# A change to a kernel

A Trainium2 kernel in raw Bass. Each change is traced through the code before it is run; then its result is given, and at the end why.

## The inputs

From the reference program:

~~~python
D_MODEL = 1024
BATCH = 1
SEQ = 512
DEPTH = 1
DEC_BATCH = 8
DEC_SEQ = 8
PAST_LEN = 4096
PAGE_SIZE = 128
BRANCH_W = 512
CHUNK = 128
GM_GROUPS = 8
GM_HD = BRANCH_W // GM_GROUPS
RW_HEADS = 8
RW_HD = BRANCH_W // RW_HEADS
RW_W_LORA = 64
RW_A_LORA = 64
RW_G_LORA = 128
RW_COLS = 3 * BRANCH_W + RW_W_LORA + RW_A_LORA + RW_G_LORA
XA_HEADS = 4
XA_HD = BRANCH_W // XA_HEADS
N_MEM = 256
N_BRANCH = 3
IN_COLS = 2 * BRANCH_W + RW_COLS + BRANCH_W + N_BRANCH * D_MODEL
IN_SPLITS = (BRANCH_W, 2 * BRANCH_W, 2 * BRANCH_W + RW_COLS, 3 * BRANCH_W + RW_COLS)
RW_SPLITS = (BRANCH_W, 2 * BRANCH_W, 3 * BRANCH_W, 3 * BRANCH_W + RW_W_LORA,
             3 * BRANCH_W + RW_W_LORA + RW_A_LORA)
N_GROUPS = 4
EXP_PER_GROUP = 8
EXP_TOPK = 2
EXP_FF = 512
RMS_EPS = 1e-6
LN_EPS = 1e-5
GN_EPS = 64e-5
kernel_name = "hybrid_gmlp_rwkv7_memxattn_hiermoe_step"
~~~

The reference program's inputs, by name, type and shape:

~~~text
x_prompt: float32 [1, 512, 1024]
x_sample: float32 [8, 8, 1024]
state_rwkv_S: float32 [1, 8, 8, 64, 64]
state_rwkv_shift: float32 [1, 8, 1792]
cache_mem_k: float32 [1, 8, 256, 4, 128]
cache_mem_v: float32 [1, 8, 256, 4, 128]
mem_prompt: float32 [1, 256, 1024]
norm1_g: float32 [1, 1024]
w_in: float32 [1, 1024, 6400]
gate_b: float32 [1, 3072]
gm_ln_g: float32 [1, 512]
gm_ln_b: float32 [1, 512]
gm_ws: float32 [1, 8, 128, 128]
gm_bs: float32 [1, 8, 128]
rw_mu: float32 [1, 1792]
rw_w0: float32 [1, 512]
rw_w2: float32 [1, 64, 512]
rw_a0: float32 [1, 512]
rw_a2: float32 [1, 64, 512]
rw_g2: float32 [1, 128, 512]
rw_k_k: float32 [1, 512]
rw_k_a: float32 [1, 512]
rw_r_k: float32 [1, 8, 64]
rw_lnx_g: float32 [1, 512]
rw_lnx_b: float32 [1, 512]
xa_wk: float32 [1, 1024, 512]
xa_wv: float32 [1, 1024, 512]
w_branch: float32 [1, 3, 512, 1024]
w_out: float32 [1, 1024, 1024]
norm2_g: float32 [1, 1024]
rg_w: float32 [1, 1024, 4]
rg_b: float32 [1, 4]
re_w: float32 [1, 4, 1024, 8]
re_b: float32 [1, 4, 8]
e_wg: float32 [1, 4, 8, 1024, 512]
e_wu: float32 [1, 4, 8, 1024, 512]
e_wd: float32 [1, 4, 8, 512, 1024]
final_g: float32 [1024]
~~~

## The kernel

This version passes the check below. Parts that the changes do not touch are left out, as marked.

~~~python
from contextlib import ExitStack
import concourse.bass as bass
import concourse.mybir as mybir
import numpy as np
from concourse.alu_op_type import AluOpType as ALU
ACT = mybir.ActivationFunctionType
AX = mybir.AxisListType
F32 = mybir.dt.float32
F32R = mybir.dt.float32r
I32 = mybir.dt.int32
U32 = mybir.dt.uint32
D = 1024
KD = D // 128
SEQ = 512
DB, DS = 8, 8
NS = DB * DS
NT = SEQ + NS
W = 512
NB = W // 128
TILES = [(128 * t, 128) for t in range(SEQ // 128)] + [(SEQ, NS)]
C = 64
# ... lines 22 to 29 left out
NG, NE = 4, 8
EX = NG * NE
FF = 512
CAP = 64
# ... lines 34 to 46 left out
    def __init__(self, sem, names, ahead=0):
        self.sem, self.names, self.at, self.ahead = sem, list(names), {}, ahead
# ... lines 49 to 52 left out
    def done(self, instruction, name):
        assert self.names[self.next % len(self.names)] == name, (self.names[self.next % len(self.names)], name)
        self.next += 1
        instruction.then_inc(self.sem, 1)
    def wait(self, engine, name, i=0):
        value = i * len(self.names) + (self.ahead * len(self.names) + self.at[name])
        if isinstance(i, int):
            engine.wait_ge(self.sem, value)
        else:
            await_round(engine, self.sem, value)
# ... lines 63 to 66 left out
        self.engine, self.sem, self.base, self.n = engine, sem, 0, 0
# ... lines 68 to 80 left out
    def add(kind, src, width, parts, tiles=KD):
# ... lines 82 to 103 left out
def build(nc, x_prompt, x_sample, state_rwkv_S, state_rwkv_shift, cache_mem_k, cache_mem_v, mem_prompt,
# ... lines 105 to 110 left out
    with ctx:
# ... lines 112 to 117 left out
        def sb(name, shape, dtype=F32, at=None):
            n = 4
            for s in shape[1:]:
                n *= s
            return nc.alloc_sbuf_tensor_at(name, shape, dtype, offset=place(n) if at is None else at)
        def sem(name):
            return ctx.enter_context(nc.semaphore(name))
        banks8 = ctx.enter_context(nc.psum_tensor("bank", [128, 8, 512], F32))
        psum = [banks8[:, b, :] for b in range(8)]
# ... lines 127 to 137 left out
        ident = sb("ident", [128, 128])
        i64 = sb("i64", [128, 64])
        ones = sb("ones", [128, 128])
        before = sb("before", [128, 128])
# ... lines 142 to 157 left out
        wh_at, spare_at = place(24576), place(24576)
# ... lines 159 to 187 left out
        mix = [sb(f"mix{n}", [128, NT], F32, spare_at + 2304 * n) for n in range(2)]
        sig = [sb(f"sig{b}", [128, NT], F32, spare_at + 4608 + 2304 * b) for b in range(NB)]
        aa = [sb(f"aa{b}", [128, NT], F32, spare_at + 13824 + 2304 * b) for b in range(NB)]
        nrm = sb("nrm", [128, 5, 2 * NB], F32, spare_at + 23040)
        ends_p = sb("ends_p", [128, RB, 9], F32, spare_at + 23232)
        sq = [sb(f"sq{b}", [128, NT], F32, z + 2304 * b) for b in range(NB)]
        gnr = [sb(f"gnr{n}", [128, 2 + n, 2 * NB], F32, e1_at + 8192 + 128 * n) for n in range(2)]
        set_at = [wh_at, spare_at + 8192, spare_at, spare_at + 16384]
# ... lines 196 to 222 left out
        wsn = sb("wsn", [NS, GG, NS], F32, z3 + 28672)
        wst = sb("wst", [NS, GG, NS], F32, z3 + 30720)
# ... lines 225 to 230 left out
        mn = sb("mn", [128, 2, D], F32, spare_at + 9216)
        mth = sb("mth", [128, KD, NM], F32R, z3 + 18432)
        mtl = sb("mtl", [128, KD, NM], F32R, z3 + 26624)
        kvs = sb("kvs", [128, KVS, 2, W], F32, z3 + 18432)
        prm = sb("prm", [128, 2 * XH, NT], F32, z3)
        qm = sb("qm", [128, XH, NT], F32, spare_at)
# ... lines 237 to 244 left out
        SKT_BANK = [6, 2]
        assert z3 + 55424 <= 229368
        oh = sb("oh", [128, 3 * NB, NT], F32R, z3)
        ol = sb("ol", [128, 3 * NB, NT], F32R, z3 + 27648)
        mt = sb("mt", [128, KD, NT], F32, z)
        xsm = sb("xsm", [128, KD, 2 * NS], F32R, z + 18432)
        gate = [sb(f"gate{n}", [128, NT], F32, z + 18432 + 2304 * n) for n in range(2)]
        prod = sb("prod", [128, NT], F32, z + 18432 + 4608)
# ... lines 253 to 258 stand in the diff
        slots = [sb(f"slot{n}", [128, 4096], F32, at) for n, at in enumerate(slot_at)]
        x2 = sb("x2", [128, 5, D], F32, z3 + 36864)
        wr = sb("wr", [128, KD, NG + EX], F32, spare_at + 22528)
        rb = sb("rb", [128, NG + EX], F32, spare_at + 23680)
        hT = sb("hT", [128, 2, 4, 128], F32, z + 18432)
        sqj = sb("sqj", [128, 512], F32, z + 23040)
# ... lines 265 to 270 stand in the diff
            n = 4
            for s in shape[1:]:
                n *= s
            t = sb(name, shape, dtype, cu)
            cu += (n + 31) // 32 * 32
            return t
        lg8 = route_tile("lg8", [128, 5, 8])
# ... lines 278 to 305 left out
        ht = [sb(f"ht{n}", [128, 4, CAP], F32, z3 + 49152 + 1024 * n) for n in range(2)]
# ... lines 307 to 321 left out
        ssqp = route_tile("ssqp", [128, D // W, 5])
# ... lines 323 to 346 left out
        WIDE_BANK = {"u": [7, 6, 0, 1, 2], "v": [3, 4, 5, 7, 6], "wk": [0, 1], "wv": [4, 5], "out": [4, 5, 6, 7, 0]}
        kinds = [u[0] for u in units]
        first_unit = {k: kinds.index(k) for k in kinds}
# ... lines 350 to 355 left out
        slot_loaded = [sem(f"slot{n}_loaded") for n in range(4)]
        stored = sem("stored")
        pool_seq, act_seq, dve_seq = sem("pool_seq"), sem("act_seq"), sem("dve_seq")
        ident_ready, consts_ready = sem("ident_ready"), sem("consts_ready")
        Steps.constant = consts_ready
        hi_ready, lo_ready, unit_used = sem("hi_ready"), sem("lo_ready"), sem("unit_used")
        ones_ready = sem("ones_ready")
# ... lines 363 to 368 stand in the diff
        dve_u = Steps(sem("dve_u"), ["u", "v"])
        TG = [(t, g) for t in range(5) for g in range(2)]
        pe_n1 = Steps(sem("pe_n1"), [("turned", *tg) for tg in TG] + ["par"])
        def both(name, t):
            return [(name, t, 0), (name, t, 1)]
        act_n1 = Steps(sem("act_n1"), ["table", ("sq", 0), ("root", 0), ("sq", 1), ("root", 1)] + both("hi", 0)
                       + [("sq", 2), ("root", 2)] + both("hi", 1) + [("sq", 3), ("root", 3)] + both("hi", 2) + [("sq", 4), ("root", 4)]
# ... lines 376 to 385 left out
        act_r = Steps(sem("act_r"), [("t", 12), ("t", 13), "tanh", "gd"] + ZA[0:2] + [("t", 4), ("t", 5)] + ZA[2:6]
                      + [("sq", 0), ("sq", 1), ("t", 6), ("t", 7)] + ZA[6:8] + [("sq", 2), ("sq", 3), "root"]
# ... lines 388 to 395 left out
        PAIRS = [(SMP, 0), (1, 2), (3, 4), (5, 6), (7,)]
# ... lines 397 to 404 left out
        pe_c = [Steps(sem(f"pe_c{a}"), [x for c in lane[a] for x in [("m", c), ("mt", c), ("mk", c)]
                                        + [("level", c, n) for n in range(levels_of[c])]]) for a in range(2)]
        dve_c = [Steps(sem(f"dve_c{a}"), [x for c in lane[a] for x in [("m", c), ("mt", c), ("x0", c), ("mk", c)]
# ... lines 408 to 429 left out
        act_gn = Steps(sem("act_gn"), [("sq", 0), ("root", 0), ("affine", 0), ("sq", 1), ("sq", 2), "xsm", "roots",
                                       ("affine", 1), ("affine", 2)])
        dve_gn = Steps(sem("dve_gn"), [("centre", 0), ("bv", 0), ("var", 0), ("inverse", 0), ("bv", 1), ("unit", 0), ("add", 0), ("o", 0),
                                       ("centre", 1), ("bv", 2), ("centre", 2), "xsm", "vars", "inverses",
# ... lines 434 to 441 left out
        pe_g = Steps(sem("pe_g"), ["w0", "w1", "ws"] + [("s", t) for t in range(5)] + [("turned", t) for t in range(5)])
# ... lines 443 to 456 left out
        dve_x = Steps(sem("dve_x"), [("lo", *x) for x in MG] + ["qm", ("max", 0), ("max", 1), ("p", 0), ("max", 2), ("turned", 0), ("p", 1), ("max", 3),
                                                                   ("turned", 1), ("p", 2), ("turned", 2), ("p", 3), ("turned", 3)]
                      + [("skt", b) for b in range(DB)] + ["smax", "sp", "sturned"])
        act_m = Steps(sem("act_m"), [("oh", n) for n in range(3)] + [("mh", d) for d in range(KD)])
        dve_m = Steps(sem("dve_m"), [("ol", n) for n in range(3)] + [("ml", d) for d in range(KD)])
# ... lines 462 to 467 left out
        yb_loaded = [[sem(f"yb{t}_{k}_loaded") for k in range(2)] for t in range(5)]
        OUTS = D // W
        ROWS_STEPS = [[("turn", 0)], [("turn", 1), ("logits", 0)], [("turn", 2), ("logits", 1)], [("turn", 3), ("logits", 2)],
                      [("turn", 4), ("logits", 3)], [("logits", 4)]]
        pe_o = Steps(sem("pe_o"), [(x[0], c, *x[1:]) for c in range(OUTS) for x in
                                   [("part", 0), ("part", 1), ("part", 2)] + ROWS_STEPS[0] + [("part", 3)] + sum(ROWS_STEPS[1:], [])])
        act_o = Steps(sem("act_o"), [(w, c, t) for c in range(OUTS) for w, t in
                                     [("sq", 0), ("sq", 1), ("ht", 0), ("sq", 2), ("ht", 1), ("sq", 3), ("ht", 2), ("ht", 3),
                                      ("sq", 4), ("ht", 4)]])
        dve_o = Steps(sem("dve_o"), ["wr"] + [x for c in range(OUTS) for x in [("h", c, t) for t in range(5)] + ([("lg", c)] if c < OUTS - 1 else [])])
# ... lines 478 to 484 left out
        pe_m = Steps(sem("pe_m"), [x for e in range(EX + 1) for x in
                                   ([("t", 0)] if e == 0 else []) + ([("gh", e), ("gu", e)] if e < EX else []) + ([("t", e + 1)] if e + 1 < EX else [])
                                   + ([("d", e - 1)] if e else []) + ([("ht", e)] if e < EX else [])])
        act_e = Steps(sem("act_e"), [("silu", e) for e in range(EX)])
        dve_e = Steps(sem("dve_e"), [x for e in range(EX + 1) for x in ([("xs", 0)] if e == 0 else [])
                                     + ([("xs", e + 1)] if e + 1 < EX else []) + ([("h", e)] if e < EX else []) + ([("y", e - 1)] if e else [])
                                     + ([("ht", e)] if e < EX else [])])
        act_f = Steps(sem("act_f"), [("scaled", 0), ("scaled", 1)]
                      + [x for t in range(5) for x in ([("scaled", t + 2)] if t < 3 else []) + [("sq", t), ("root", t)]])
# ... lines 494 to 498 left out
        def moe_sp(sp):
# ... lines 500 to 533 left out
            for t, (t0, tn) in enumerate(TILES):
                for k in range(2):
                    sp.dma_start(yb[t][0:tn, D * k:D * k + D], y_d.rearrange("(n k) d -> n k d", k=2)[t0:t0 + tn, k, :])\
# ... lines 537 to 541 left out
            sp.dma_start(y_sample.rearrange("b t d -> (b t) d"), h[0:NS, 4, :]).then_inc(stored, 16)
            sp.wait_ge(stored, 16 * (6 + NB + 5))
        def idle_products(pe, bank, n):
            for _ in range(n):
                pe.matmul(psum[bank][:, 0:128], ones[:, :], before[:, :], start=True, stop=True)
        def expert_in(pe, out, x, wg, wu, part=range(KD)):
            for k in part:
                tok = x[:, k % 4, 64 * (k // 4):64 * (k // 4) + 64]
                pe.matmul(out[64:128, :], tok, wg[:, FF * k:FF * k + FF], start=(k == 0), stop=(k == KD - 1))
                mm = pe.matmul(out[0:64, :], tok, wu[:, FF * k:FF * k + FF], start=(k == 0), stop=(k == KD - 1))
            return mm
        def expert_out(pe, out, hidden, wd, part=range(4)):
            for f in part:
                for c in range(2):
                    mm = pe.matmul(out[64 * c:64 * c + 64, :], hidden[:, f, :], wd[:, D * f + 512 * c:D * f + 512 * c + 512],
# ... lines 557 to 600 stand in the diff
            square(2)
            turned(1)
            square(3)
            turned(2)
            turned(3)
            square(4)
# ... lines 607 to 619 stand in the diff
                dve_o.done(dve.tensor_copy(lg[0:NS, 4, :], psum[3][0:NS, 4 * 36:5 * 36]), ("lg", 0))
            else:
                dve.memset(lg8[:, :, :], -1e30)
                dve_t.done(dve.memset(sel[:, :, :], 0.0), "clear")
                act_o.wait(dve, ("sq", c, 4))
                dve_o.wait(dve, "wr")
                dve_t.done(dve.tensor_reduce(ssq[:, 0:5], ssqp[:, :, :].rearrange("p c t -> p t c"), AX.X, ALU.add), "sumsq")
                dve_t.wait(dve, "sumsq")
# ... lines 628 to 631 left out
        def moe_pe(pe):
            for n in (3, 4, 5):
                rows_step(pe, OUTS - 1, n)
# ... lines 635 to 637 left out
            pe.matmul(places, before[:, :], sel[:, :, :], start=True, stop=False, skip_group_check=True)
            for o in range(5):
                mm = pe.matmul(places[:, o + 1:6, :], ones[:, :], sel[:, o, :].unsqueeze(1).to_broadcast([128, 5 - o, EX]),
                               start=False, stop=(o == 4), skip_group_check=True)
# ... lines 642 to 644 left out
            for n in range(10):
                tn = TILES[n % 5][1]
# ... lines 647 to 651 left out
            for i in range(2):
                for t, (_, tn) in enumerate(TILES):
                    to = psum[6 - 2 * i][:, 128 * t:128 * t + tn] if t < 4 else psum[5][:, 64 * i:64 * i + 64]
                    for p in (0, 64):
                        mm = pe.matmul(to[p:p + 64, :], wcol[0:tn, 5 * i + t, :], ident[0:tn, 0:tn], start=True, stop=True)
            pe_t.done(mm, "weights")
            idle_products(pe, 7, 8)
            def turn_in(e):
                pe.wait_ge(gathered[e % 2], 16 * (e // 2 + 1))
                for c in range(4):
                    mm = pe.transpose(psum[2][:, 128 * c:128 * c + 128], xg[e % 2][:, c:512:4], ident[:, :])
# ... lines 663 to 672 left out
            def down(e):
                dve_e.wait(pe, ("ht", e))
# ... lines 675 to 678 left out
                for f in range(2):
                    pe.wait_ge(eslot_loaded[(3 * e + 2) % NSLOT][f], 16 * ((3 * e + 2) // NSLOT + 1))
                    mm = expert_out(pe, psum[4 + e % 2], ht[e % 2], slots[(3 * e + 2) % NSLOT], range(2 * f, 2 * f + 2))
                pe_m.done(mm, ("d", e))
            def turn_h(e):
                dve_e.wait(pe, ("h", e))
                if e >= 1:
                    dve_e.wait(pe, ("ht", e - 1))
                for f in range(4):
                    mm = pe.transpose(psum[3][:, CAP * f:CAP * f + CAP], h2[:, 256 * (f // 2) + f % 2:256 * (f // 2) + 256:2], ident[0:CAP, 0:CAP])
                pe_m.done(mm, ("ht", e))
            def mix_h(t):
                tn = TILES[t][1]
                for c in range(2):
                    mm = pe.matmul(psum[MIX_BANK[t][c]][0:tn, :], ident[0:tn, 0:tn], h[0:tn, t, 512 * c:512 * c + 512],
                                   start=True, stop=False, skip_group_check=True)
                return mm
            def mix_y(t, i):
                t0, tn = TILES[t]
                for c in range(2):
                    mm = pe.matmul(psum[MIX_BANK[t][c]][0:tn, :], wsel[64 * c:64 * c + 64, i, t0:t0 + tn], yo[i][64 * c:64 * c + 64, :],
# ... lines 700 to 733 left out
        def moe_act(act, seq):
# ... lines 735 to 737 left out
            dve_o.wait(act, ("h", OUTS - 1, 4))
            for t, (t0, tn) in enumerate(TILES):
                act_t.done(act.activation(x2[0:tn, t, :], h[0:tn, t, :], ACT.Identity, scale=rstd[0:tn, t:t + 1]), ("x2", t))
            for t, (t0, tn) in enumerate(TILES):
                act_t.wait(act, ("x2", t))
                act.dma_start(xn2_d[t0:t0 + tn, :], x2[0:tn, t, :]).then_inc(x2_stored, 16)
# ... lines 744 to 764 left out
            for t, (_, tn) in enumerate(TILES):
# ... lines 766 to 768 left out
                if t >= 1:
                    act_f.wait(act, ("sq", t - 1))
                act_f.done(act.activation(sqx[0:tn, :], h[0:tn, t, :], ACT.Square, accum_out=ssq[0:tn, t:t + 1]), ("sq", t))
                act_f.wait(act, ("sq", t))
                act_f.done(act.activation(rstd[0:tn, t:t + 1], ssq[0:tn, t:t + 1], ACT.Sqrt, bias=rstd[0:tn, 6:7], scale=1.0 / D),
                           ("root", t))
        def moe_dve(dve, seq):
# ... lines 776 to 778 left out
            pe_o.wait(dve, ("logits", OUTS - 1, 4))
            dve_o.wait(dve, ("lg", OUTS - 2))
# ... lines 781 to 879 left out
            for e in range(EX + 1):
                if e + 1 < EX:
                    evacuate(e + 1)
                if e < EX:
                    act_e.wait(dve, ("silu", e))
                    if e >= 1:
                        pe_m.wait(dve, ("ht", e - 1))
# ... lines 887 to 892 left out
                if e < EX:
                    pe_m.wait(dve, ("ht", e))
                    if e >= 2:
                        pe_m.wait(dve, ("d", e - 2))
                    dve_e.done(dve.tensor_copy(ht[e % 2][:, :, :], psum[3][:, 0:256].rearrange("p (f n) -> p f n", n=CAP)), ("ht", e))
# ... lines 898 to 924 left out
        def moe_pool(pool, seq):
            act_m.wait(pool, ("oh", 2))
            dve_m.wait(pool, ("ol", 2))
# ... lines 928 to 936 left out
            act_o.wait(pool, ("sq", OUTS - 1, 4))
# ... lines 938 to 961 left out
        pe_n = Steps(sem("pe_n"), ["t", "gu", "ht", "y"])
        act_n = Steps(sem("act_n"), ["silu", "ht"])
        dve_n = Steps(sem("dve_n"), ["xs", "h", "y"])
        pool_n = Steps(sem("pool_n"), ["index"])
# ... lines 966 to 980 left out
        def general_pe(pe):
            with pe.If(some_overflow(pe)):
                with pe.Fori(0, EX) as e:
                    with pe.Fori(0, MORE) as j:
# ... lines 985 to 996 left out
                        act_n.wait(pe, "ht", r)
                        pe_n.done(expert_out(pe, psum[4], ht[0], slots[2]), "y")
                dve_n.wait(pe, "y", EX * MORE - 1)
        def general_act(act):
            dve_e.wait(act, ("h", EX - 1))
            with act.If(some_overflow(act)):
                with act.Fori(0, EX) as e:
                    with act.Fori(0, MORE) as j:
# ... lines 1005 to 1007 left out
                        pe_n.wait(act, "ht", r)
# ... lines 1009 to 1030 left out
        def general_pool(pool, seq):
# ... lines 1032 to 1035 left out
            with pool.If(some_overflow(pool)):
# ... lines 1037 to 1041 left out
                with pool.Fori(0, EX) as e:
                    with pool.Fori(0, MORE) as j:
# ... lines 1044 to 1046 left out
                        pool_n.done(pool.tensor_copy(is_[:, 0:1], ist[:, :, :].rearrange("p j e -> p (j e)")[:, at]), "index")
                        pool_n.wait(pool, "index", r)
# ... lines 1049 to 1056 left out
        def _(sp):
# ... lines 1058 to 1088 left out
            sp.dma_start(x_sb[0:NS, 4, :], x_sample.rearrange("b t d -> (b t) d")).then_inc(x_loaded[4], 16)
# ... lines 1090 to 1151 left out
            sp.dma_start(wr[:, :, 0:NG], rg_w[0].rearrange("(k p) n -> p k n", p=128)).then_inc(wr_loaded, 16)
            for g in range(NG):
                sp.dma_start(wr[:, :, NG + NE * g:NG + NE * g + NE], re_w[0, g].rearrange("(k p) n -> p k n", p=128))\
# ... lines 1155 to 1176 left out
            sp.dma_start(h[0:NS, 4, :], x_sample.rearrange("b t d -> (b t) d")).then_inc(x2_loaded, 16)
            moe_sp(sp)
        @block.tensor
        def _(pe):
            def unit(u, between=None, parts=(0, 1)):
                kind, n, _, c0, c1, tiles = units[u]
# ... lines 1183 to 1188 left out
                if kind in ("rwkv", "q", "merge"):
                    def rows(tile0, wcols, nk, xh_, xl_, m):
                        for part, cols in ((pair(u, m)[:, 0, 0:256], slice(0, 256)), (pair(u, m)[:, 1, 0:320], slice(256, NT))):
                            for k in range(nk):
                                w_h = whi[:, (tile0 + k) * (c1 - c0) + wcols:(tile0 + k) * (c1 - c0) + wcols + 128]
                                w_l = wlo[:, (tile0 + k) * (c1 - c0) + wcols:(tile0 + k) * (c1 - c0) + wcols + 128]
                                pe.matmul(part, w_h, xh_(k, cols), start=(k == 0), stop=False)
                                pe.matmul(part, w_h, xl_(k, cols), start=False, stop=False)
# ... lines 1197 to 1200 left out
                    if kind == "merge":
                        b = (n // 2) % 3
                        if 0 in parts:
                            rows(0, 0, KD, xn_(xnh), xn_(xnl), 0)
# ... lines 1205 to 1208 left out
                        if n < 6 and n % 2 == 0:
                            dve_m.wait(pe, ("ol", b))
                        mm = rows(KD, 0, NB, lambda k, c: oh[:, NB * b + k, c], lambda k, c: ol[:, NB * b + k, c], 1)
                    else:
                        for m in range(2):
                            mm = rows(0, 128 * m, KD, xn_(xnh), xn_(xnl), m)
                            if m == 0:
                                pe_q.done(mm, f"half{n}")
# ... lines 1217 to 1224 stand in the diff
                        elif (kind, half, t) == ("u", 0, 1):
                            act_st.wait(pe, "sfin")
                        elif (kind, half, t) == ("u", 0, 2):
                            dve_gn.wait(pe, ("unit", 1))
                        elif (kind, half, t) == ("u", 0, 4):
                            dve_gn.wait(pe, ("o", 2))
                            act_gn.wait(pe, "xsm")
                        elif (kind, half, t) == ("v", 0, 3):
                            act_u.wait(pe, ("u", 1))
                        elif (kind, n, t) == ("out", 0, 4):
                            act_evac.wait(pe, u - 1)
                            dve_evac.wait(pe, u - 1)
# ... lines 1237 to 1263 stand in the diff
                    for m in range(2):
                        out = psum[WIDE_BANK[kind][m]][:, :]
                        for k in range(4):
                            x_h, x_l = mth[:, 4 * n + k, 128 * m:128 * m + 128], mtl[:, 4 * n + k, 128 * m:128 * m + 128]
                            w_h, w_l = whi[:, 512 * k:512 * k + 512], wlo[:, 512 * k:512 * k + 512]
                            pe.matmul(out, x_h, w_h, start=(n == 0 and k == 0), stop=False)
                            pe.matmul(out, x_l, w_h, start=False, stop=False)
                            mm = pe.matmul(out, x_h, w_l, start=False, stop=(n == 1 and k == 3))
# ... lines 1272 to 1274 left out
                if kind == "out" and half == 1:
                    rows_step(pe, c, 2)
# ... lines 1277 to 1280 left out
            def idle_ident(n):
                for _ in range(n):
                    pe.matmul(psum[7][:, 0:128], ident[:, :], ident[:, :], start=True, stop=True)
            def idle_quarters(n):
                for _ in range(n):
                    for r, c in ((0, 0), (64, 64), (0, 64), (64, 0)):
                        pe.matmul(psum[6 + r // 64][c:c + 64, 0:64], ident[r:r + 64, r:r + 64], ident[r:r + 64, r:r + 64],
                                  start=True, stop=True)
            def turn_tile(t):
                dve_n1.wait(pe, ("xn", t))
                t0, tn = TILES[t]
                for g in range(2):
# ... lines 1293 to 1295 left out
                    for k in range(4):
                        mm = pe.transpose(psum[TURN_BANK[n]][:, 128 * k:128 * k + tn],
                                          x_sb[0:tn, t, 512 * g + 128 * k:512 * g + 128 * k + 128], ident[0:tn, 0:tn])
                    pe_n1.done(mm, ("turned", t, g))
            PARTS = (slice(0, 256), slice(256, NT))
            def rwkv_part(u, m, n):
# ... lines 1302 to 1304 left out
                for k in range(KD):
# ... lines 1306 to 1308 left out
                    mm = pe.matmul(part, wlo[:, w_], xnh[:, k, cols], start=False, stop=(k == KD - 1))
# ... lines 1310 to 1326 left out
            pe.transpose(psum[7][:, 0:npar], rows[0:npar, :], ident[0:npar, 0:npar])
            pe_n1.done(pe.transpose(psum[7][:, 128:128 + GG], okr[:, :], ident[0:GG, 0:GG]), "par")
# ... lines 1329 to 1331 left out
            def decay_or_rate(n):
# ... lines 1333 to 1342 left out
                pe_r.done(pe.matmul(psum[7][:, 0:NS], lhs, pt[p:p + 64, 12, SEQ:NT], start=True, stop=True), (w, b))
            def norms():
                act_r.wait(pe, ("sq", NB - 1))
# ... lines 1346 to 1431 left out
            def level(c, n):
                a, t, last = place_of[c][1], sx[set_of[c]], levels_of[c] - 1
                if n == 0:
                    dve_c[a].wait(pe, ("mt", c))
# ... lines 1436 to 1481 left out
            def turn_pair(w, it):
                act_turn.wait(pe, TURNS[TURNS.index((w, it)) - 1])
                if it > 1 or w != "v":
                    dve_turn.wait(pe, (("k", it - 1) if w == "v" else ("vbk"["vbk".index(w) - 1], it)) if len(PAIRS[it]) > 1
# ... lines 1486 to 1488 left out
                t0, tn = C * PAIRS[it][0], C * len(PAIRS[it])
# ... lines 1490 to 1548 left out
            def sample_y(bank):
                for b, q in each_head():
                    mm = pe.matmul(head(bank, q, b), us_t[q, b, :], sx[set_of[SMP]][q, 0, b, :], start=False, stop=True,
                                   skip_group_check=True)
# ... lines 1553 to 1584 left out
            def gn_var(part, bank, tiles, tn):
                act_gn.wait(pe, ("sq", part))
# ... lines 1587 to 1608 left out
            for it in range(ROUNDS):
# ... lines 1610 to 1612 left out
                for n in range(6):
# ... lines 1614 to 1688 left out
                    if it == 4:
# ... lines 1690 to 1696 left out
                        elif n == 2:
                            dve_gn.wait(pe, ("bv", 0))
                            act_gn.wait(pe, ("sq", 0))
# ... lines 1700 to 1840 left out
            for t in range(4):
                act_x.wait(pe, ("turned", t))
                dve_x.wait(pe, ("turned", t))
# ... lines 1844 to 1891 left out
            dve_m.wait(pe, ("ml", 3))
# ... lines 1893 to 1901 left out
        def unit_raw(u):
            _, _, _, c0, c1, tiles = units[u]
            return ring[:, u % 4, 0:tiles * (c1 - c0)].rearrange("p (k n) -> p k n", n=c1 - c0)
        def unit_high(u):
            _, _, _, c0, c1, tiles = units[u]
            return wh[:, u % 3, 0:tiles * (c1 - c0)].rearrange("p (k n) -> p k n", n=c1 - c0)
        def unit_low(u):
            _, _, _, c0, c1, tiles = units[u]
# ... lines 1910 to 1921 left out
        def _(act):
# ... lines 1923 to 1931 left out
            def root(t):
# ... lines 1933 to 1935 left out
                act_n1.wait(act, ("sq", t))
                act_n1.done(act.activation(rstd[:, t:t + 1], ssq[:, t:t + 1], ACT.Sqrt, bias=rstd[:, 7:8], scale=1.0 / D), ("root", t))
            def high(t):
                t0, tn = TILES[t]
                for g in range(2):
                    pe_n1.wait(act, ("turned", t, g))
# ... lines 1942 to 1975 left out
            def square(b):
                dve_r.wait(act, ("mixed", NB + b))
                act_r.done(act.activation(sq[b][:, :], pt[:, NB + b, 0:NT], ACT.Square, scale=par[:, P_KK + b:P_KK + b + 1]), ("sq", b))
# ... lines 1979 to 2156 left out
            for u in range(first_unit["q"], first_unit["q"] + 2):
                upto(u + 3, split)
                n = units[u][1]
                pe_q.wait(act, f"half{n}")
# ... lines 2161 to 2167 left out
            for t, (t0, tn) in enumerate(TILES):
                pe_g.wait(act, ("turned", t))
                act_g.done(act.activation(o_gm[:, :, t0:t0 + tn],
# ... lines 2171 to 2173 left out
            act_evac.done(act.activation(kn[:, :, :], banks8[:, WIDE_BANK["wk"][0]:WIDE_BANK["wk"][0] + 2, :], ACT.Copy),
# ... lines 2175 to 2180 left out
            def exps(name, rows, n, bank):
                dve_x.wait(act, ("max", name) if name is not None else "smax")
                for x in range(rows):
                    e = act.activation(probs[n][:, x, :], psum[bank + x // 2][:, NM * (x % 2):NM * (x % 2) + NM], ACT.Exp,
                                       bias=smxs[n][:, 1, x:x + 1], scale=128 ** -0.5, accum_out=smxs[n][:, 2, x:x + 1])
                act_x.done(e, ("p", name) if name is not None else "sp")
            def half_turned(t):
                pe_x.wait(act, ("turned", t))
                act_x.done(act.activation(prts[t % 2][:, 0:4, :], psum[2][:, :].rearrange("p (n t) -> p n t", t=128), ACT.Copy),
                           ("turned", t))
# ... lines 2191 to 2201 left out
            act_evac.done(act.activation(vn[:, :, :], banks8[:, WIDE_BANK["wv"][0]:WIDE_BANK["wv"][0] + 2, :], ACT.Copy),
# ... lines 2203 to 2226 left out
            act_x.done(act.activation(o_xa[:, :, SEQ:NT], psum[2][:, 0:XH * NS].rearrange("p (x t) -> p x t", t=NS),
                                      ACT.Copy), "so")
            act_x.wait(act, "so")
            for n, o in enumerate((o_gm, o_rw, o_xa)):
                act_m.done(act.activation(oh[:, NB * n:NB * n + NB, :], o[:, :, :], ACT.Copy), ("oh", n))
            for u in range(first_unit["merge"], first_unit["out"]):
                upto(min(u + 3, len(units)), split)
                act.wait_ge(unit_used, u + 1)
                n = units[u][1]
                b, d = (n // 2) % 3, 2 * (n // 6) + n % 2
                bias = par[:, P_GB + KD * b + d:P_GB + KD * b + d + 1]
                if n >= 2:
                    dve_evac.wait(act, u - 2)
                elif n == 0:
                    dve_m.wait(act, ("ol", 2))
                act.activation(two(gate[n % 2][:, 0:SEQ]), prompt_of(u, 0), ACT.Sigmoid, bias=bias)
# ... lines 2243 to 2249 stand in the diff
            moe_act(act, seq)
        @block.vector
        def _(dve):
            seq = Sequence(dve, dve_seq)
            upto = split_plan()
            def split(u):
                dve.wait_ge(hi_ready, u + 1)
                dve.tensor_tensor(unit_low(u), unit_raw(u), unit_high(u).bitcast(F32), ALU.subtract)\
# ... lines 2258 to 2261 left out
            def normed(t):
                tn = TILES[t][1]
# ... lines 2264 to 2267 left out
            def rest(t):
                t0, tn = TILES[t]
                for g in range(2):
                    act_n1.wait(dve, ("hi", t, g))
                    dve_n1.done(dve.tensor_tensor(xnl[:, 4 * g:4 * g + 4, t0:t0 + tn],
                                                  psum[TURN_BANK[2 * t + g]][:, :].rearrange("p (k n) -> p k n", n=128)[:, :, 0:tn],
                                                  xnh[:, 4 * g:4 * g + 4, t0:t0 + tn].bitcast(F32), ALU.subtract), ("lo", t, g))
# ... lines 2275 to 2296 left out
            def mixed(b):
                t, mu = mix[MIX.index(b) % 2], par[:, P_MU + b:P_MU + b + 1]
# ... lines 2299 to 2309 left out
            def unit_rows(b):
# ... lines 2311 to 2313 left out
                dve_r.done(dve.scalar_tensor_tensor(ra[:, b, NC, 1, :], pt[:, NB + b, SEQ:NT], kk, psum[7][:, 0:NS],
# ... lines 2315 to 2334 left out
                    dve_r.done(dve.tensor_tensor(bb[:, b, :], bb[:, b, :], sig[b][:, :], ALU.mult), ("done", b))
# ... lines 2336 to 2392 left out
            def masks(pair_):
# ... lines 2394 to 2401 left out
                for a, c in enumerate(pair_):
                    pe_c[a].wait(dve, ("mt", c))
                    dve_c[a].done(dve.tensor_tensor(sx[set_of[c]][:, 0:2, :, :], halves(2 * a), up_of(c), ALU.mult), ("mt", c))
                for a, c in enumerate(pair_):
                    dve_c[a].wait(dve, ("mt", c))
# ... lines 2407 to 2520 left out
                            dve_gn.done(dve.tensor_tensor(o0, o0, g0_rows(gbv[0]), ALU.add), ("add", 0))
# ... lines 2522 to 2534 left out
            dve_gn.done(dve.tensor_copy(xsm[:, :, NS:2 * NS], xnl[:, :, SEQ:NT].bitcast(F32)), "xsm")
# ... lines 2536 to 2546 left out
                dve_gn.done(dve.tensor_tensor(o_late[part], o_late[part], late_rows(part, gbv[part][:, :, :]), ALU.add), ("add", part))
# ... lines 2548 to 2591 left out
            for n, (m, g) in enumerate(MG):
                act_x.wait(dve, ("hi", m, g))
                cut = (slice(None), slice(4 * g, 4 * g + 4), slice(128 * m, 128 * m + 128))
                dve_x.done(dve.tensor_tensor(mtl[cut], psum[n][:, :].rearrange("p (k n) -> p k n", n=128),
                                             mth[cut].bitcast(F32), ALU.subtract), ("lo", m, g))
            upto(first_unit["wv"] + 2, split)
            dve.wait_ge(qm_clear, 1)
            for x in range(XH):
                last = dve.tensor_copy(qm[:, x, :].rearrange("p (b n) -> p b n", n=NS + DS)[:, :, 0:DS],
# ... lines 2601 to 2619 left out
            def half_turned(t):
                pe_x.wait(dve, ("turned", t))
                dve_x.done(dve.tensor_copy(prts[t % 2][:, 4:8, :], psum[3][:, :].rearrange("p (n t) -> p n t", t=128)), ("turned", t))
# ... lines 2623 to 2647 left out
            for n, o in enumerate((o_gm, o_rw, o_xa)):
                act_m.wait(dve, ("oh", n))
                dve_m.done(dve.tensor_tensor(ol[:, NB * n:NB * n + NB, :], o[:, :, :], oh[:, NB * n:NB * n + NB, :].bitcast(F32),
                                             ALU.subtract), ("ol", n))
            for u in range(first_unit["merge"], first_unit["out"]):
# ... lines 2653 to 2656 left out
                if n == 0:
                    dve_m.wait(dve, ("ol", 2))
                else:
                    dve_evac.wait(dve, u - 1)
                dst = mt[:, d, :] if b == 0 else prod[:, :]
                dve.tensor_tensor(two(dst[:, 0:SEQ]), two(gate[n % 2][:, 0:SEQ]), prompt_of(u, 1), ALU.mult)
                last = dve.tensor_tensor(dst[:, SEQ:NT], gate[n % 2][:, SEQ:NT], sample_of(u, 1), ALU.mult)
                if b > 0:
                    seq(last)
                    last = dve.tensor_tensor(mt[:, d, :], mt[:, d, :], prod[:, :], ALU.add)
                dve_evac.done(last, u)
# ... lines 2668 to 2674 stand in the diff
            dve.memset(ssqp[:, :, :], float(D) / OUTS)
            dve.wait_ge(wr_loaded, 16 * 7)
            dve.wait_ge(g2_loaded, 32)
            dve_o.done(dve.tensor_tensor(wr[:, :, :], wr[:, :, :], par[:, P_G2:P_G2 + KD].unsqueeze(2).to_broadcast([128, KD, NG + EX]),
                                         ALU.mult), "wr")
            dve.wait_ge(x2_loaded, 16 * 5)
            for c in range(OUTS):
                upto(len(units), split)
# ... lines 2683 to 2685 left out
        def _(pool):
# ... lines 2687 to 2690 left out
            seq(pool.memset(ident[:, :], 0.0))
            pool.affine_select(out=ident[:, :], in_=ident[:, :], compare_op=ALU.not_equal, fill=1.0, base=0, pattern=[[-1, 128]],
# ... lines 2693 to 2722 left out
                pool_r.done(pool.tensor_copy(ends_p[:, b, :], pt[:, b, SEQ:585:9]), ("last", b))
# ... lines 2724 to 2730 left out
            pool_g.done(pool.affine_select(out=wsn[:, :, :], in_=wsn[:, :, :], compare_op=ALU.is_ge, fill=0.0, base=0,
                                           pattern=[[0, GG], [-1, NS]], channel_multiplier=1), "causal")
# ... lines 2733 to 2758 left out
~~~

## The check

Each version is built for the chip and then run in the instruction-level simulator with its race detector on. The run must end, and the outputs must be finite and agree with the reference within bounds. A version can fail by a data race, a semaphore race, a deadlock, NaN or inf, wrong values, a read of memory that it has not written, or a refusal by the build. The simulator fills memory that was never written with NaN and refuses most reads of bytes that still belong to an earlier tile. The race detector takes semaphore waits and drains, with what follows from them, as order. Queue order serves between TensorE's matmuls and transposes, except in the row-tile case below; on another engine it does not order a compute instruction's write after an earlier compute instruction's read, whatever the distance. It also counts as data races, when nothing orders them, two engines on one PSUM bank and 32-partition quadrant, reads included; two matmuls from different row tiles of one tiling mode into one bank and quadrant; and two Pool instructions in which different Q7 cores both read or both write the same 16 partitions, the cores being counted from each operand's start partition. A wait on an engine's compute instruction covers its earlier compute instructions. Most reads of SBUF or PSUM bytes last written under another tensor's name are refused, padding included.

## Change 1, to the kernel above

~~~diff
--- before.py
+++ after.py
@@ -253,6 +253,7 @@
         assert z3 + 55296 <= 229368
         mh = sb("mh", [128, KD, NT], F32R, spare_at)
         ml = sb("ml", [128, KD, NT], F32R, z)
+        msm = sb("msm", [128, KD, 2 * NS], F32R, spare_at + 18432)
         h_at = z3
         h = sb("h", [128, 5, D], F32, h_at)
         slot_at = [xnh_at, xnh_at + 16384, z3 + 20480, ring_at + 16384, wh_at, ring_at, wh_at + 16384, wh_at + 32768, z]
@@ -265,6 +266,7 @@
         iota_i = sb("iota_i", [128, CAP], I32, z + 25344)
         iota_f = sb("iota_f", [128, CAP], F32, z + 25600)
         far = sb("far", [128, SPAN * CAP * EX // 128], I32, z + 25856)
+        samples_in = sem("samples_in")
         cu = z
         def route_tile(name, shape, dtype=F32):
             nonlocal cu
@@ -363,6 +365,7 @@
         act_evac = Steps(sem("act_evac"), [u for u, k in enumerate(kinds) if k not in WIDE or (k in ("wk", "wv") and units[u][1] == 1)])
         dve_evac = Steps(sem("dve_evac"), [u for u, k in enumerate(kinds) if k not in WIDE])
         UV_ORDER = [4, 0, 1, 2, 3]
+        OUT_ORDER = [4, 0, 1, 2, 3]
         UV = [(k, t) for k in ("u", "v") for t in UV_ORDER]
         pe_u = Steps(sem("pe_u"), [(k, t) for k, t in UV if t != UV_ORDER[-1]])
         act_u = Steps(sem("act_u"), [x for k in ("u", "v") for x in [("part", k), (k, 0), (k, 4), (k, 1), (k, 2), (k, 3)]])
@@ -557,44 +560,46 @@
                                    start=(f == 0), stop=(f == 3))
             return mm
         def rows_step(pe, c, n):
-            for what, t in ROWS_STEPS[n]:
-                t0, tn = TILES[t]
+            for what, i in ROWS_STEPS[n]:
+                t = OUT_ORDER[i]
+                tn = TILES[t][1]
                 if what == "turn":
-                    dve_o.wait(pe, ("h", c, t))
-                    if t >= 2:
-                        act_o.wait(pe, ("ht", c, t - 2))
+                    dve_o.wait(pe, ("h", c, i))
+                    if i >= 2:
+                        act_o.wait(pe, ("ht", c, i - 2))
                     for k in range(4):
                         d = 512 * c + 128 * k
-                        mm = pe.transpose(psum[1 + t % 2][:, 128 * k:128 * k + tn], h[0:tn, t, d:d + 128], ident[0:tn, 0:tn])
-                    pe_o.done(mm, ("turn", c, t))
+                        mm = pe.transpose(psum[1 + i % 2][:, 128 * k:128 * k + tn], h[0:tn, t, d:d + 128], ident[0:tn, 0:tn])
+                    pe_o.done(mm, ("turn", c, i))
                 else:
-                    if t == 0:
+                    if i == 0:
                         dve_o.wait(pe, ("lg", c - 1) if c else "wr")
-                    act_o.wait(pe, ("ht", c, t))
+                    act_o.wait(pe, ("ht", c, i))
                     for k in range(4):
-                        mm = pe.matmul(psum[3][0:tn, 36 * t:36 * t + 36], hT[:, t % 2, k, 0:tn], wr[:, 4 * c + k, :],
+                        mm = pe.matmul(psum[3][0:tn, 36 * t:36 * t + 36], hT[:, i % 2, k, 0:tn], wr[:, 4 * c + k, :],
                                        start=(k == 0), stop=(k == 3))
-                    pe_o.done(mm, ("logits", c, t))
+                    pe_o.done(mm, ("logits", c, i))
         def out_act(act, c):
             if c == 0:
                 dve_o.wait(act, "wr")
                 act.activation(rstd[:, 7:8], ones[:, 0:1], ACT.Sqrt)
-            def square(t):
+            def square(i):
+                t = OUT_ORDER[i]
                 tn = TILES[t][1]
-                dve_o.wait(act, ("h", c, t))
-                if t or c:
-                    act_o.wait(act, ("sq", c, t - 1) if t else ("sq", c - 1, 4))
+                dve_o.wait(act, ("h", c, i))
+                if i or c:
+                    act_o.wait(act, ("sq", c, i - 1) if i else ("sq", c - 1, 4))
                 act_o.done(act.activation(sqj[0:tn, :], h[0:tn, t, 512 * c:512 * c + 512], ACT.Square,
-                                          accum_out=ssqp[0:tn, c, t:t + 1]), ("sq", c, t))
-            def turned(t):
-                tn = TILES[t][1]
-                pe_o.wait(act, ("turn", c, t))
-                if t >= 2:
-                    pe_o.wait(act, ("logits", c, t - 2))
+                                          accum_out=ssqp[0:tn, c, t:t + 1]), ("sq", c, i))
+            def turned(i):
+                tn = TILES[OUT_ORDER[i]][1]
+                pe_o.wait(act, ("turn", c, i))
+                if i >= 2:
+                    pe_o.wait(act, ("logits", c, i - 2))
                 elif c:
-                    pe_o.wait(act, ("logits", c - 1, 3 + (t + 1) % 2))
-                act_o.done(act.activation(hT[:, t % 2, :, 0:tn], psum[1 + t % 2][:, :].rearrange("p (k n) -> p k n", n=128)[:, :, 0:tn],
-                                          ACT.Copy), ("ht", c, t))
+                    pe_o.wait(act, ("logits", c - 1, 3 + (i + 1) % 2))
+                act_o.done(act.activation(hT[:, i % 2, :, 0:tn], psum[1 + i % 2][:, :].rearrange("p (k n) -> p k n", n=128)[:, :, 0:tn],
+                                          ACT.Copy), ("ht", c, i))
             square(0)
             square(1)
             turned(0)
@@ -607,13 +612,20 @@
             turned(4)
         def out_dve(dve, c):
             cols = slice(512 * c, 512 * c + 512)
-            for t, (_, tn) in enumerate(TILES):
-                if t < 4:
-                    pe_o.wait(dve, ("part", c, t))
+            for i, t in enumerate(OUT_ORDER):
+                tn = TILES[t][1]
+                if i < 4:
+                    pe_o.wait(dve, ("part", c, i))
                 else:
                     dve.wait_ge(unit_used, first_unit["out"] + 2 * c + 2)
                 hv = h[0:tn, t, cols]
-                dve_o.done(dve.tensor_tensor(hv, hv, psum[WIDE_BANK["out"][t]][0:tn, :], ALU.add), ("h", c, t))
+                part = psum[WIDE_BANK["out"][t]]
+                add = dve.tensor_tensor(hv, hv, part[0:tn, :], ALU.add)
+                if t == 4:
+                    add.then_inc(samples_in, 1)
+                    dve.wait_ge(samples_in, c + 1)
+                    add = dve.tensor_tensor(hv, hv, part[NS:2 * NS, :], ALU.add)
+                dve_o.done(add, ("h", c, i))
             if c < OUTS - 1:
                 pe_o.wait(dve, ("logits", c, 4))
                 dve.tensor_copy(lg[:, 0:4, :], psum[3][:, 0:4 * 36].rearrange("p (t n) -> p t n", n=36))
@@ -1217,8 +1229,9 @@
                 elif kind in ("u", "v", "out"):
                     half, c = n % 2, n // 2
                     hi_, lo_ = (mh, ml) if kind == "out" else (xnh, xnl)
-                    order = UV_ORDER if kind != "out" and half else range(5)
-                    for t in order:
+                    order = (UV_ORDER if kind != "out" else OUT_ORDER) if half else range(5)
+                    side = msm if kind == "out" else xsm
+                    for i, t in enumerate(order):
                         t0, tn = TILES[t]
                         if (kind, half, t) == ("u", 0, 0):
                             dve_st.wait(pe, ("s", NC - 1))
@@ -1237,27 +1250,29 @@
                         elif (kind, n, t) == ("out", 1, 0):
                             dve_m.wait(pe, ("ml", KD - 1))
                         elif (kind, half) == ("out", 0) and c:
-                            dve_o.wait(pe, ("h", c - 1, t))
+                            dve_o.wait(pe, ("h", c - 1, OUT_ORDER.index(t)))
                         bank = psum[WIDE_BANK[kind][t]]
                         for k in range(4):
                             x_h, x_l = hi_[:, 4 * half + k, t0:t0 + tn], lo_[:, 4 * half + k, t0:t0 + tn]
                             w_h, w_l = whi[:, 512 * k:512 * k + 512], wlo[:, 512 * k:512 * k + 512]
                             first, last = half == 0 and k == 0, half == 1 and k == 3
-                            if kind != "out" and t == 4:
+                            if t == 4:
+                                if kind == "out":
+                                    x_h = msm[:, 4 * half + k, 0:NS]
                                 if not first:
                                     pe.matmul(bank[0:tn, :], x_h, w_l, start=False, stop=False, skip_group_check=True)
-                                mm = pe.matmul(bank[:, :], xsm[:, 4 * half + k, :], w_h, start=first, stop=last, skip_group_check=True)
+                                mm = pe.matmul(bank[:, :], side[:, 4 * half + k, :], w_h, start=first, stop=last, skip_group_check=True)
                                 if first:
                                     mm = pe.matmul(bank[0:tn, :], x_h, w_l, start=False, stop=False, skip_group_check=True)
                                 continue
                             for x_, w_, a, z_ in ((x_h, w_h, first, False), (x_l, w_h, False, False), (x_h, w_l, False, last)):
                                 mm = pe.matmul(bank[0:tn, :], x_, w_, start=a, stop=z_)
-                        if half == 1 and kind == "out" and t < 4:
-                            pe_o.done(mm, ("part", c, t))
+                        if half == 1 and kind == "out" and i < 4:
+                            pe_o.done(mm, ("part", c, i))
                         elif half == 1 and kind != "out" and t != UV_ORDER[-1]:
                             pe_u.done(mm, (kind, t))
-                        if kind == "out" and half == 1 and t in (2, 3):
-                            rows_step(pe, c, t - 2)
+                        if kind == "out" and half == 1 and i in (2, 3):
+                            rows_step(pe, c, i - 2)
                         if kind == "out" and half == 0 and c and t < 3:
                             rows_step(pe, c - 1, t + 3)
                 else:
@@ -2243,7 +2258,8 @@
                 act_evac.done(act.activation(gate[n % 2][:, SEQ:NT], sample_of(u, 0), ACT.Sigmoid, bias=bias), u)
                 if b == 2:
                     dve_evac.wait(act, u)
-                    act_m.done(act.activation(mh[:, d, :], mt[:, d, :], ACT.Copy), ("mh", d))
+                    act.activation(msm[:, d, 0:NS], mt[:, d, SEQ:NT], ACT.Copy)
+                    act_m.done(act.activation(mh[:, d, 0:SEQ], mt[:, d, 0:SEQ], ACT.Copy), ("mh", d))
             for c in range(OUTS):
                 upto(len(units), split)
                 out_act(act, c)
@@ -2668,7 +2684,8 @@
                 if b == 2:
                     dve_evac.wait(dve, u)
                     act_m.wait(dve, ("mh", d))
-                    dve_m.done(dve.tensor_tensor(ml[:, d, :], mt[:, d, :], mh[:, d, :].bitcast(F32), ALU.subtract), ("ml", d))
+                    dve.tensor_tensor(msm[:, d, NS:2 * NS], mt[:, d, SEQ:NT], msm[:, d, 0:NS].bitcast(F32), ALU.subtract)
+                    dve_m.done(dve.tensor_tensor(ml[:, d, 0:SEQ], mt[:, d, 0:SEQ], mh[:, d, 0:SEQ].bitcast(F32), ALU.subtract), ("ml", d))
             dve.memset(lg[:, :, :], 0.0)
             dve.memset(half_row[0:64, :], -2.0)
             dve.memset(half_row[64:128, :], -1.0)
~~~

### Trace

1. The hunks in the diff's order.
- `msm`: new F32R `[128, KD, 2 * NS]` at `spare_at + 18432`.
- `samples_in`: new semaphore.
- `OUT_ORDER = [4, 0, 1, 2, 3]`.
- `rows_step`, `square`, `turned`: step names now count positions `i`; tile `t = OUT_ORDER[i]`; banks 1, 2, 3, `hT`, `ssqp`.
- `out_dve`: walks `OUT_ORDER`; tile 4 is added in two DVE instructions, rows 0-63 and then 64-127 of bank 0.
- `unit` for "out": second halves run in `OUT_ORDER`; tile 4 uses `msm` as a 128-column stationary operand.
- ACT merge: `mh` only for columns 0:SEQ, and `msm[:, d, 0:NS]`.
- DVE merge: `ml` only for columns 0:SEQ, and `msm[:, d, NS:2 * NS]`.

2. Space of `msm`. `mh` takes 8 * 576 * 4 = 18432 bytes, so it ends at `spare_at + 18432`. `msm` takes 8 * 128 * 4 = 4096 and ends at 22528, exactly where `wr` begins. The spare block is 24576 long, so the placement fits beside `mh`, `wr` and `rb`.

3. Does anything still read the unwritten sample columns of `mh` and `ml`? For t = 4 the slice `x_l = lo_[..., t0:t0+tn]` is formed, but the branch replaces `x_h` by `msm[:, 4 * half + k, 0:NS]`, uses `side` for the other product, and ends in `continue`. No matmul reads those columns.

4. Arithmetic of tile 4. `bank[:, :]` with 128 stationary columns gives rows 0-63 = hi times w_h and rows 64-127 = lo times w_h. The extra matmul adds hi times w_l to rows 0-63. At half 0, k = 0 the wide matmul has `start=first` and goes first, clearing all four quadrants of bank 0; the narrow one follows with start False. At half 1, k = 3 the wide one is last. The sum of both row blocks is the three-term product wanted.

5. The two DVE adds. `hv` is SBUF partitions 0-63 and `part[NS:2 * NS, :]` is PSUM partitions 64-127, 64 rows starting at 64. Each instruction has one PSUM tensor and one SBUF tensor. The Trainium skill's VectorE page limits a Vector instruction to one PSUM tensor and puts the cross-quadrant hang on two SBUF inputs, so neither applies. Does the second add read stale `hv`? The first does `then_inc(samples_in, 1)` and `dve.wait_ge(samples_in, c + 1)` follows: values 1 and 2 for c = 0, 1, with a single incrementer. That closes the read-after-write.

6. Step order of `pe_o`. For c = 0, half 1: i = 0..3 are tiles 4, 0, 1, 2. `("part", c, 0)`, `1`, `2`, then `rows_step(pe, c, 0)` gives turn 0; `("part", c, 3)`, then `rows_step(pe, c, 1)` gives turn 1 and logits 0; i = 4 is tile 3 with no part step, and `rows_step(pe, c, 2)` follows. This matches the declared list. The last matmul is tile 3's, and DVE's i = 4 waits on `unit_used`, which is also tile 3. Those positions agree.

7. Does c = 1, half 0 overwrite a bank still being read? Tile t waits `("h", 0, OUT_ORDER.index(t))`: t = 0 waits position 1, t = 3 position 4, t = 4 position 0. Position 0 is done by the second add, so both halves of bank 0 have been read. `rows_step(pe, 0, 3)` at t = 0 wants `h` position 3, whose parts were issued earlier. No cycle appears.

8. Helper indices. `square(i)` writes `ssqp[0:tn, c, t:t + 1]`, logits go to column `36 * t`, while `hT` and the turn banks alternate by `i`. Waits use `i` throughout. ACT's reads of `h` follow `("h", c, i)`, and `moe_act` waits position 4, the last DVE add.

9. Who orders `msm` before PE's reads? Writers for d = 7 are ACT, ahead of `("mh", 7)`, and DVE, ahead of `("ml", 7)`. A wait on `("ml", 7)` covers both, because DVE waited on `("mh", 7)`. Out unit 0 reads d = 0..3, covered by `dve_m.wait(pe, ("ml", 3))`.

10. Out unit 1 reads d = 4..7. Its guard is `elif (kind, n, t) == ("out", 1, 0): dve_m.wait(pe, ("ml", KD - 1))`, which fires when t is 0. The order for half 1 is now 4, 0, 1, 2, 3. At i = 0 the tuple is ("out", 1, 4), and no printed branch matches: `("out", 0, 4)` needs n = 0, and the last branch needs half 0 and c nonzero. So tile 4's matmuls, up to `side[:, 7, :]`, are issued before the wait. Formerly tile 0 came first and one wait covered all five.

11. Does an earlier wait cover d = 7? At ("out", 0, 4) PE waits `act_evac` and `dve_evac` for u - 1, the last merge unit, n = 23, with d = 2 * 3 + 1 = 7. DVE's step comes at `dve_evac.done(last, u)`; only afterwards comes `dve_evac.wait(dve, u)`, the wait on `("mh", d)`, and the `msm` write. ACT likewise finishes its gate step, then waits DVE's `u` before copying into `msm`. So that wait covers d = 6 from n = 22, and not d = 7.

12. Could the weights of out unit 1 bring the order? ACT's merge loop calls `upto(min(u + 3, len(units)), split)` at the top of each iteration; at u = n 23's unit the bound is the first out unit plus 2. `upto(len(units), split)` points to an exclusive bound, so out unit 1's high part is issued before the d = 7 copy. DVE's call is in lines left out; the same lookahead would put its low part before `("ml", 7)`. The unit's opening waits are left out too. Nothing printed orders d = 7.

13. Timing does not help. Unit 0's many matmuls probably give DVE and ACT time to finish, so values may well come out right, but the race detector takes only waits and drains as order. PE's read of `msm[:, 7, :]` and the writes by ACT and DVE are a read and writes of the same SBUF bytes with nothing between them.

14. Weighing. Space, arithmetic, bank reuse, step order and the new add pair close. The misplaced guard for ("out", 1) leaves `msm[:, 7, :]` unordered on every schedule, and no deadlock or refusal is visible ahead of it. The forecast is a data race on `msm`, with only the left-out opening waits of `unit` able to change that.

Verdict before the run: it fails with a data race (chance of passing: 7 in 100).

### Result

The version failed with a data race.

~~~text
RaceCondition: Single-core race (core 0)
READ(msm_172) without proper synchronization with prior op WRITE(msm_172) which is Activation instruction #433, but this READ is only synchronized with Activation instructions through #432.
Prior Instruction I-9483 : ACT Activation wait:S[dve_evac]>=33 out=[dt.float32r@msm_172_set+896:[[1024, 128], [1, 64]]] in=[dt.float32@mt_165_set+4544:[[4608, 128], [1, 64]], 0, 1, 0] func=ActivationFunctionType.Copy 
Current Instruction I-6677 :  PE Matmult out=[dt.float32@bank_set:[[4096, 64], [1, 512]]] in=[dt.float32r@low_68_set+5632:[[8192, 128], [1, 512]], dt.float32r@msm_172_set+896:[[1024, 128], [1, 64]]] start_tensor_calc=False stop_tensor_calc=False tile_size=(128, 64) tile_position=(0, 0) 
~~~

## Trying a fix

Steps 10 and 11 found this fault. The message's READ at `msm_172_set+896` is element 7 * 128, so d = 7, in the narrow product of out unit 1. It is synchronized through Activation #432, while the copy is #433. The `("ml", KD - 1)` guard must fire at the first tile, `OUT_ORDER[0]`.

~~~diff
--- before.py
+++ after.py
@@ -1248,5 +1248,5 @@
                             act_evac.wait(pe, u - 1)
                             dve_evac.wait(pe, u - 1)
-                        elif (kind, n, t) == ("out", 1, 0):
+                        elif (kind, n, t) == ("out", 1, OUT_ORDER[0]):
                             dve_m.wait(pe, ("ml", KD - 1))
                         elif (kind, half) == ("out", 0) and c:
~~~

The wait on `("ml", KD - 1)` now precedes every matmul of out unit 1. It covers DVE's `msm` write and, through DVE's wait on `("mh", 7)`, ACT's copy #433; tiles 0 to 3 follow it in PE order. No earlier branch takes ("out", 1, 4). DVE needs nothing from unit 1 to reach that step, so no cycle is added. The remaining risk is a hidden fault in the reordered steps or left-out users of the spare block. Chance of passing: 88 in 100.

The patched version passed the check.

The run confirms that the moved guard orders ACT's copy and DVE's write of `msm` ahead of PE's reads; the patched version was not run on a chip. It cures the fault and keeps the change whole. It gives up only the overlap of tile 4's matmuls in out unit 1 with the split of d = 7. That overlap was unsafe for the products of k = 3, which read d = 7; those of k = 0 to 2 read d = 4 to 6, which step 11's waits already covered. The printed lines show no other guard to mend.

## Why change 1 failed

The rule comes from the message and the Trainium skill's overview page: engines run independently and synchronize only through semaphores. Before the change tile 0 came first in the second half, so the same wait stood ahead of tile 4 as well. A chip is exposed too, though unit 0's matmuls may usually hide it.

The trace in hindsight. Steps 10 and 11 decided it: the guard that tile 4 never meets, and the evacuation steps of n = 23, signalled before the d = 7 copy. Step 5 names the wrong page: the limit of one PSUM tensor input stands on the skill's PSUM page. Step 12 rested on left-out lines and a guessed bound of `upto`; the result settles that the opening waits of `unit` do not order ACT's copy. DVE's half of d = 7, which step 13 also names, is not reported by the message, but it is unordered as well: DVE writes it after its wait on `("mh", 7)`, so an order after that write would have covered ACT's copy too, and no wait stands between the reported matmul and the wide one that reads DVE's half. The patched version passed with the guard moved and nothing else, so no second fault was hidden behind the first.

To carry over. When a loop's order changes, check each wait guarded by a fixed index: it, or another wait that gives the same order, must still come before the first iteration that reads or writes what it protects, as with `("out", 1, 0)` once tile 4 leads.
